# A change to a kernel

A Trainium2 kernel in Tile. Each change is traced through the code before it is run; then its result is given, and at the end why.

## The inputs

From the reference program:

~~~python
D_MODEL = 1024
BATCH = 1
SEQ = 256
DEPTH = 2
GRID_W = 64
NA_HEADS = 4
NA_HEAD_DIM = 64
NA_KH = 8
NA_KW = 16
NA_QB = 16
MLA_HEADS = 4
MLA_Q_LORA = 256
MLA_KV_LORA = 128
MLA_NOPE = 64
MLA_ROPE = 32
MLA_V = 64
GQA_HEADS = 8
GQA_KV_HEADS = 2
GQA_HEAD_DIM = 64
N_BRANCHES = 3
FFN_HIDDEN = -(-8 * D_MODEL // (3 * 256)) * 256
Q_BLOCK = 128
ROPE_THETA = 10000.0
AXIAL_THETA = 10000.0
NORM_EPS = 1e-6
N_MOD = 6
kernel_name = "hybrid_na_mla_gqa_encoder"
_drawn_inputs = setup_inputs
def setup_inputs(seed: int = 0) -> dict:
    key = jax.random.key(seed)
    ks = jax.random.split(key, 24)
    f32 = jnp.float32
    def w(k, shape, fan_in):
        return jax.random.normal(k, shape, f32) * fan_in ** -0.5
    def gain(k, shape):
        return 1.0 + 0.02 * jax.random.normal(k, shape, f32)
    L, D = DEPTH, D_MODEL
    return {
        "x": jax.random.normal(ks[0], (BATCH, SEQ, D), f32),
        "c": jax.random.normal(ks[1], (BATCH, D), f32),
        "ada_w": w(ks[2], (L, D, N_MOD * D), D),
        "ada_b": 0.02 * jax.random.normal(ks[3], (L, N_MOD * D), f32),
        "norm_mix_g": gain(ks[4], (L, D)),
        "norm_ffn_g": gain(ks[5], (L, D)),
        "w_in": w(ks[6], (L, D, _in_cols()), D),
        "na_rpb": 0.1 * jax.random.normal(ks[7], (L, NA_HEADS, 2 * NA_KH - 1, 2 * NA_KW - 1), f32),
        "mla_q_norm_g": gain(ks[8], (L, MLA_Q_LORA)),
        "mla_kv_norm_g": gain(ks[9], (L, MLA_KV_LORA)),
        "mla_w_uq": w(ks[10], (L, MLA_Q_LORA, MLA_HEADS * (MLA_NOPE + MLA_ROPE)), MLA_Q_LORA),
        "mla_w_ukv": w(ks[11], (L, MLA_KV_LORA, MLA_HEADS * (MLA_NOPE + MLA_V)), MLA_KV_LORA),
        "gqa_q_norm_g": gain(ks[12], (L, GQA_HEAD_DIM)),
        "gqa_k_norm_g": gain(ks[13], (L, GQA_HEAD_DIM)),
        "w_br_na": w(ks[14], (L, NA_HEADS * NA_HEAD_DIM, D), NA_HEADS * NA_HEAD_DIM),
        "w_br_mla": w(ks[15], (L, MLA_HEADS * MLA_V, D), MLA_HEADS * MLA_V),
        "w_br_gqa": w(ks[16], (L, GQA_HEADS * GQA_HEAD_DIM, D), GQA_HEADS * GQA_HEAD_DIM),
        "w_out": w(ks[17], (L, D, D), D),
        "ffn_w_gate_up": w(ks[18], (L, D, 2 * FFN_HIDDEN), D),
        "ffn_w_down": w(ks[19], (L, FFN_HIDDEN, D), FFN_HIDDEN),
        "final_norm_g": gain(ks[20], (D,)),
    }
def setup_inputs(seed=0):
    import zlib
    import numpy as np
    out = dict(_drawn_inputs(seed))
    spreads = {}
    factors = {'norm_mix_g': 6.47,
     'norm_ffn_g': 3.02,
     'na_rpb': 4.574,
     'mla_q_norm_g': 8.0,
     'mla_kv_norm_g': 8.0,
     'gqa_q_norm_g': 8.0,
     'gqa_k_norm_g': 8.0,
     'final_norm_g': 2.969}
    for name, (base, spread) in spreads.items():
        noise = np.random.default_rng([zlib.crc32(name.encode()), seed]).standard_normal(out[name].shape)
        drawn = base * np.exp(spread * noise) if base else spread * noise
        out[name] = __import__('jax').numpy.asarray(drawn.astype(out[name].dtype))
    for name, factor in factors.items():
        out[name] = (out[name] * factor).astype(out[name].dtype)
    return out
~~~

## The kernel

This version passes the check below. Parts that the changes do not touch are left out, as marked.

~~~python
from contextlib import ExitStack
import numpy as np
import concourse.bass as bass
import concourse.tile as tile
from concourse import mybir
from concourse._compat import with_exitstack
F32 = mybir.dt.float32
F32R = mybir.dt.float32r
AF = mybir.ActivationFunctionType
ALU = mybir.AluOpType
AX = mybir.AxisListType
P = 128
L = 2
S = 256
D = 1024
NT = S // P
KC = D // P
W = 64
EPS = 1e-6
NEG = -3.0e38
FF = 2816
FFC = FF // P
LAG = 4
DC = 9
DEF = 8
DH = 10
DM = 4
SD = 2
DO = 2
DG = 4
DN = 4
@with_exitstack
def encoder_kernel(ctx: ExitStack, tc: tile.TileContext, x, consts, cols, rows, ada_b, rpb, ada_w, w_in,
                   w_uq, w_ukv, w_na, w_mla, w_gqa, w_out, w_gu, w_dn, fng, out):
    nc = tc.nc
    cpool = ctx.enter_context(tc.tile_pool(name="cpool", bufs=1))
    act = ctx.enter_context(tc.tile_pool(name="act", bufs=2))
    rawp = ctx.enter_context(tc.tile_pool(name="rawp", bufs=5))
    spl = ctx.enter_context(tc.tile_pool(name="spl", bufs=7))
    s4p = ctx.enter_context(tc.tile_pool(name="s4p", bufs=12))
    s2p = ctx.enter_context(tc.tile_pool(name="s2p", bufs=2))
    tmp = ctx.enter_context(tc.tile_pool(name="tmp", bufs=6))
    ppl = ctx.enter_context(tc.tile_pool(name="ppl", bufs=4))
    modp = ctx.enter_context(tc.tile_pool(name="modp", bufs=2))
    smp = ctx.enter_context(tc.tile_pool(name="smp", bufs=4))
    psmm = ctx.enter_context(tc.tile_pool(name="psmm", bufs=4, space=bass.MemoryType.PSUM))
    pstp = ctx.enter_context(tc.tile_pool(name="pstp", bufs=3, space=bass.MemoryType.PSUM))
    pso = ctx.enter_context(tc.tile_pool(name="pso", bufs=1, space=bass.MemoryType.PSUM))
    uid = [0]
    def nm(s):
        uid[0] += 1
        return f"{s}_{uid[0]}"
    def t4(shape, dtype=F32):
        return s4p.tile(shape, dtype, tag="s4", name=nm("s4"))
    def t2(shape, dtype=F32):
        return tmp.tile(shape, dtype, tag="tm", name=nm("tm"))
    def sm(n):
        return smp.tile([P, n], F32, tag=f"sm{n}", name=nm("sm"))
    def tpb():
        return pstp.tile([P, 512], F32, tag="tp", name=nm("tp"))
    x_sb = cpool.tile([P, NT, D], F32, name="x_sb")
    NCOL = cols.shape[1]
    cols_sb = cpool.tile([P, NCOL], F32, name="cols_sb")
    nc.sync.dma_start(cols_sb, cols)
    NCON = consts.shape[1]
    con = cpool.tile([P, NCON], F32, name="con")
    nc.sync.dma_start(con, consts)
    o = 0
    axC = con[:, o:o + 128].rearrange("p (t d) -> p t d", t=NT); o += 128
    axS = con[:, o:o + 128].rearrange("p (t d) -> p t d", t=NT); o += 128
    mlC = con[:, o:o + 64].rearrange("p (t d) -> p t d", t=NT); o += 64
    mlS = con[:, o:o + 64].rearrange("p (t d) -> p t d", t=NT); o += 64
    mask = con[:, o:o + 64]; o += 64
    ident = con[:, o:o + P]; o += P
    ones = cpool.tile([P, 1], F32, name="ones")
    nc.vector.memset(ones, 1.0)
    onesr = cpool.tile([P, P], F32R, name="onesr")
    nc.vector.tensor_copy(onesr, ones.to_broadcast([P, P]))
    nhalf = cpool.tile([P, 8], F32, name="nhalf")
    nc.vector.memset(nhalf, -0.5)
    sc = cpool.tile([P, KC], F32, name="sc")
    nc.scalar.activation(sc, cols_sb[:, 0:KC], AF.Silu)
    def colp(l, kind, j0, n):
        base = KC + l * 64 + {"b": 0, "gm": 48, "gf": 56}[kind]
        return cols_sb[:, base + j0: base + j0 + n]
    def rstd_of(ms, n):
        r = sm(n)
        nc.gpsimd.tensor_tensor(out=r, in0=ms, in1=nhalf[:, 0:n], op=ALU.pow)
        return r
    mods = {}
    def col_mod(l, m, j0, n, acc):
        if (l, m) not in mods:
            mods[(l, m)] = modp.tile([P, KC], F32, tag=f"c{m}", name=nm("cm"))
        dst = mods[(l, m)][:, j0:j0 + n]
        ps = tpb()
        pv = ps.rearrange("p (j q) -> p j q", j=4)
        for j in range(n):
            nc.tensor.transpose(pv[:, j, :], acc[:, j * P:(j + 1) * P], ident)
        red = sm(4)[:, 0:n]
        nc.vector.tensor_reduce(out=red, in_=pv[:, 0:n, :], op=ALU.add, axis=AX.X)
        bcol = colp(l, "b", m * KC + j0, n)
        if m in (1, 4):
            r2 = sm(4)[:, 0:n]
            nc.vector.tensor_tensor(out=r2, in0=red, in1=bcol, op=ALU.add)
            g = colp(l, "gm" if m == 1 else "gf", j0, n)
            nc.vector.scalar_tensor_tensor(out=dst, in0=r2, scalar=1.0, in1=g, op0=ALU.add, op1=ALU.mult)
        else:
            nc.vector.tensor_tensor(out=dst, in0=red, in1=bcol, op=ALU.add)
    def ada_acc(acc, raw, kc0, nk):
        for j in range(nk):
            kc = kc0 + j
            if kc == 0:
                nc.vector.tensor_scalar_mul(acc, raw[:, j, :], sc[:, 0:1])
            else:
                nc.vector.scalar_tensor_tensor(out=acc, in0=raw[:, j, :], scalar=sc[:, kc:kc + 1], in1=acc,
                                               op0=ALU.mult, op1=ALU.add)
    def ada_quarter_load(l, m, q, u):
        c0 = m * D + q * 256
        raw = t4([P, 4, 256])
        nc.sync.dma_start(raw, ada_w[l, u * 512:(u + 1) * 512, c0:c0 + 256].rearrange("(k p) n -> p k n", p=P))
        return raw
    def ada_quarter_dve(l, ms, q, raws):
        accs = {m: modp.tile([P, 512], F32, tag="acc", name=nm("acc"))[:, 0:256] for m in ms}
        for kc in range(KC):
            for m in ms:
                ada_acc(accs[m], raws[(m, kc // 4)][:, kc % 4:kc % 4 + 1, :], kc, 1)
        for m in ms:
            col_mod(l, m, q * 2, 2, accs[m])
    def ada_quarter_pe(l, m, q, raws):
        if (l, m) not in mods:
            mods[(l, m)] = modp.tile([P, KC], F32, tag=f"c{m}", name=nm("cm"))
        ps = tpb()
        for kc in range(KC):
            nc.tensor.matmul(ps[0:1, 0:256], sc[:, kc:kc + 1], raws[(m, kc // 4)][:, kc % 4, :], start=(kc == 0),
                             stop=(kc == KC - 1))
        row = smp.tile([1, 256], F32, tag="row", name=nm("row"), bufs=1)
        nc.scalar.copy(row, ps[0:1, 0:256])
        pc = tpb()
        for j in range(2):
            nc.tensor.matmul(pc[:, j:j + 1], row[0:1, j * P:(j + 1) * P], ones[0:1, 0:1], start=True, stop=True)
        nc.vector.tensor_tensor(out=mods[(l, m)][:, q * 2:q * 2 + 2], in0=pc[:, 0:2],
                                in1=colp(l, "b", m * KC + q * 2, 2), op=ALU.add)
    def ada_units(l, m, hf, row):
        st = {}
        def unit(u):
            def go():
                if u == 0:
                    st["acc"] = modp.tile([P, 512], F32, tag="acc", name=nm("acc"))
                raw = rawp.tile([P, 2, 512], F32, tag="raw", name=nm("raw"))
                c0 = m * D + hf * 512
                nc.sync.dma_start(raw, ada_w[l, u * 256:(u + 1) * 256, c0:c0 + 512].rearrange("(k p) n -> p k n", p=P))
                ada_acc(st["acc"], raw, 2 * u, 2)
                if u == 3:
                    fin()
            return go
        def fin():
            acc = st["acc"]
            if not row:
                later(DG, lambda: col_mod(l, m, hf * 4, 4, acc))
                return
            if hf == 0:
                mods[(l, m)] = modp.tile([P, D], F32, tag="G", name=nm("G"), bufs=1)
            bb = t2([P, 512])
            c0 = m * D + hf * 512
            nc.sync.dma_start(bb, ada_b[l, c0:c0 + 512].partition_broadcast(P))
            ah, al = t2([P, 512], F32R), t2([P, 512], F32R)
            split_to(ah, al, acc)
            def b_():
                ps = tpb()
                nc.tensor.matmul(ps, onesr, ah, start=True, stop=False)
                nc.tensor.matmul(ps, onesr, al, start=False, stop=True)
                nc.vector.tensor_tensor(out=mods[(l, m)][:, hf * 512:(hf + 1) * 512], in0=ps, in1=bb, op=ALU.add)
            later(DG, b_)
        return [unit(u) for u in range(4)]
    def act_tiles():
        return (act.tile([P, KC, S], F32R, tag="hi", name=nm("hi")),
                act.tile([P, KC, S], F32R, tag="lo", name=nm("lo")))
    def split_to(hi_ap, lo_ap, src):
        nc.scalar.copy(hi_ap, src)
        nc.vector.tensor_tensor(out=lo_ap, in0=src, in1=hi_ap.bitcast(F32), op=ALU.subtract)
    def sumsq(t, hf, ss):
        junk = t2([P, 512])
        nc.scalar.activation(junk, x_sb[:, t, hf * 512:(hf + 1) * 512], AF.Square, scale=1.0 / 32.0,
                             accum_out=ss[:, hf:hf + 1])
    def x_rstd(t, ss):
        ms = sm(1)
        nc.gpsimd.tensor_scalar(out=ms, in0=ss[:, 0:1], scalar1=ss[:, 1:2], scalar2=EPS, op0=ALU.add, op1=ALU.add)
        return rstd_of(ms, 1)
    def x_scaled(t, r, hf):
        xs = t2([P, 512])
        nc.vector.tensor_scalar_mul(xs, x_sb[:, t, hf * 512:(hf + 1) * 512], r)
        return xs
    def transposed(xs):
        ps = tpb()
        pv = ps.rearrange("p (j q) -> p j q", j=4)
        for j in range(4):
            nc.tensor.transpose(pv[:, j, :], xs[:, j * P:(j + 1) * P], ident)
        return pv
    def modulate(t, kc0, n, xT, A, B, hT):
        full = t2([P, 512])
        fv = full.rearrange("p (j q) -> p j q", j=4)
        for j in range(n + 1):
            if j < n:
                kc = kc0 + j
                nc.scalar.activation(fv[:, j, :], xT[:, j, :], AF.Identity, scale=A[:, kc:kc + 1], bias=B[:, kc:kc + 1])
            if j >= 1:
                kc = kc0 + j - 1
                split_to(hT[0][:, kc, t * P:(t + 1) * P], hT[1][:, kc, t * P:(t + 1) * P], fv[:, j - 1, :])
    def norm(t, ss, A, B, hT):
        r = x_rstd(t, ss)
        xs = [x_scaled(t, r, hf) for hf in range(2)]
        def b_():
            for hf in range(2):
                modulate(t, hf * 4, 4, transposed(xs[hf]), A, B, hT)
        later(DN, b_)
    items = []
    state = {}
    def add(srcs, nk, n, mm, post=None, pre=()):
        items.append(dict(srcs=srcs, nk=nk, n=n, mm=mm, post=post, pre=list(pre)))
        return items[-1]
    def load_split(it):
        nk, n = it["nk"], it["n"]
        raw = rawp.tile([P, 2, 512], F32, tag="raw", name=nm("raw"))
        c = 0
        for src in it["srcs"]:
            w = src.shape[1]
            nc.sync.dma_start(raw[:, 0:nk, c:c + w], src.rearrange("(k p) n -> p k n", p=P))
            c += w
        if it.get("native"):
            it["w"] = raw
            return
        hi = spl.tile([P, 2, 512], F32R, tag="whi", name=nm("whi"))
        lo = spl.tile([P, 2, 512], F32R, tag="wlo", name=nm("wlo"))
        split_to(hi[:, 0:nk, 0:n], lo[:, 0:nk, 0:n], raw[:, 0:nk, 0:n])
        it["w"] = (hi, lo)
    def group(units_src, nkc, n, lhs, post, kc0=0, pres=None):
        ps = {}
        nu = (nkc + 1) // 2
        for u in range(nu):
            nk = min(2, nkc - 2 * u)
            def mm(t, it, u=u, nk=nk):
                if u == 0:
                    ps[t] = psmm.tile([P, 512], F32, tag="mm", name=nm("mm"))
                if it.get("native"):
                    for j in range(nk):
                        kc = 2 * u + j
                        nc.tensor.matmul(ps[t][:, 0:n], state["hF"][kc // 4][:, kc % 4, t * P:(t + 1) * P],
                                         it["w"][:, j, 0:n], start=(kc == 0), stop=(kc == nkc - 1))
                    return
                hi, lo = it["w"]
                for j in range(nk):
                    kc = 2 * u + j
                    first, last = kc == 0, kc == nkc - 1
                    nc.tensor.matmul(ps[t][:, 0:n], lhs(t, 0, kc), hi[:, j, 0:n], start=first, stop=False)
                    nc.tensor.matmul(ps[t][:, 0:n], lhs(t, 0, kc), lo[:, j, 0:n], start=False, stop=False)
                    nc.tensor.matmul(ps[t][:, 0:n], lhs(t, 1, kc), hi[:, j, 0:n], start=False, stop=last)
            pf = None
            if u == nu - 1:
                pf = lambda t: post(t, ps[t])
            add(units_src(u), nk, n, mm, pf)
    def lhs_of(T, off=0):
        return lambda t, part, kc: T[part][:, off + kc, t * P:(t + 1) * P]
    def kslice(w2d, c0, n):
        return lambda u: [w2d[u * 256:(u + 1) * 256, c0:c0 + n]]
    side = {}
    flush = set()
    cur = [0]
    deferred = []
    def later(k, fn):
        deferred.append((cur[0] + k, fn))
    def run_due(now):
        due = [f for d, f in deferred if d <= now]
        deferred[:] = [(d, f) for d, f in deferred if d > now]
        for f in due:
            f()
    def at(i, fn):
        side.setdefault(i, []).append(fn)
    ssn = {}
    def new_ss(key):
        ssn[key] = {t: smp.tile([P, 2], F32, tag="ss", name=nm("ss")) for t in range(NT)}
        return ssn[key]
    def layer(l):
# ... lines 283 to 285 left out
        i0 = len(items)
        def params():
            rw = cpool.tile([P, 512], F32, tag="rw", name=nm("rw"))
            nc.sync.dma_start(rw, rows[l].partition_broadcast(P))
            st["rw"] = rw
            for nme, g0 in (("q", 384), ("k", 448)):
                gC = cpool.tile([P, NT, 64], F32, tag=f"gC{nme}", name=nm("gC"))
                gS = cpool.tile([P, NT, 64], F32, tag=f"gS{nme}", name=nm("gS"))
# ... lines 294 to 303 left out
            st["kpe"] = cpool.tile([P, NT, 32], F32, tag="kpe", name=nm("kpe"))
            st["rq"] = cpool.tile([P, NT, 8], F32, tag="rq", name=nm("rq"))
        def na_bias():
            st["bias"] = []
            for t in range(NT):
# ... lines 309 to 319 left out
        def lazy(key, shape):
            if key not in st:
                st[key] = t4(shape)
            return st[key]
        win = w_in[l]
        def post_g1(t, ps):
# ... lines 326 to 339 left out
            nc.vector.scalar_tensor_tensor(out=cn[:, 256:384], in0=c[:, 256:384], scalar=r[:, 1:2], in1=rw[:, 256:384],
                                           op0=ALU.mult, op1=ALU.mult)
            def b_():
                tpt = tpb()
                tv = tpt.rearrange("p (j q) -> p j q", j=4)
# ... lines 345 to 359 left out
        def post_ga(t, ps):
            q = t2([P, 512])
            nc.scalar.copy(q, ps)
            def b_():
                tpt = tpb()
                tv = tpt.rearrange("p (j q) -> p j q", j=4)
                for j in range(4):
                    nc.tensor.transpose(tv[:, j, :], q[:, j * P:(j + 1) * P], ident)
                nc.scalar.copy(lazy("qkT", [P, 4, S])[:, :, t * P:(t + 1) * P], tv)
            later(DEF, b_)
        def rope64(dst, tmpv, xin, C, Sg, H):
            xv = xin.rearrange("p (h d) -> p h d", h=H)
            nc.vector.tensor_tensor(out=dst.rearrange("p (h d) -> p h d", h=H), in0=xv,
                                    in1=C.unsqueeze(1).to_broadcast([P, H, 64]), op=ALU.mult)
            x5 = xin.rearrange("p (h a b i) -> p h a b i", h=H, a=2, b=2)
            t5 = tmpv.rearrange("p (h a b i) -> p h a b i", h=H, a=2, b=2)
            s4 = Sg.rearrange("p (a b i) -> p a b i", a=2, b=2)
            for b in range(2):
                nc.vector.tensor_tensor(out=t5[:, :, :, b, :], in0=x5[:, :, :, 1 - b, :],
                                        in1=s4[:, :, b, :].unsqueeze(1).to_broadcast([P, H, 2, 16]), op=ALU.mult)
            nc.vector.tensor_tensor(out=dst, in0=dst, in1=tmpv, op=ALU.add)
        def post_gc(t, ps):
# ... lines 382 to 397 left out
            def b_():
                tpt = tpb()
                tv = tpt.rearrange("p (j q) -> p j q", j=4)
                for j in range(2):
                    nc.tensor.transpose(tv[:, j, :], rt[:, 256 + j * P:256 + (j + 1) * P], ident)
                if t == 0:
                    st["kcT"] = s2p.tile([P, 2, S], F32, tag="s2", name=nm("kcT"))
                nc.scalar.copy(st["kcT"][:, :, t * P:(t + 1) * P], tv[:, 0:2, :])
            later(DEF, b_)
        def post_gd(t, ps):
            q = t2([P, 512])
            nc.scalar.copy(q, ps)
            a = t2([P, 512])
            nc.scalar.activation(a, q, AF.Square, scale=0.125)
            ssq = sm(8)
            nc.vector.tensor_reduce(out=ssq, in_=a.rearrange("p (h d) -> p h d", h=8), op=ALU.add, axis=AX.X)
            ms = sm(8)
            nc.vector.tensor_scalar_add(ms, ssq, EPS)
            r = rstd_of(ms, 8)
            nc.gpsimd.tensor_scalar_mul(st["rq"][:, t, :], r, 0.125)
            rt = t2([P, 512])
            rope64(rt, a, q, st["gCq"][:, t, :], st["gSq"][:, t, :], 8)
            def b_():
                tpt = tpb()
                tv = tpt.rearrange("p (j q) -> p j q", j=4)
                for j in range(4):
                    nc.tensor.transpose(tv[:, j, :], rt[:, j * P:(j + 1) * P], ident)
                nc.scalar.copy(lazy("qcT", [P, 4, S])[:, :, t * P:(t + 1) * P], tv)
            later(DEF, b_)
        def heads_T(src, dst, t):
            tpt = tpb()
            tv = tpt.rearrange("p (j q) -> p j q", j=4)
            for h in range(4):
                nc.tensor.transpose(tv[0:96, h, :], src[:, h * 96:(h + 1) * 96], ident)
            nc.scalar.copy(dst[0:96, :, t * P:(t + 1) * P], tv[0:96, :, :])
        def post_uq(t, ps):
            q = t2([P, 384])
            nc.scalar.copy(q, ps[:, 0:384])
            qv = q.rearrange("p (h d) -> p h d", h=4)
            pe = qv[:, :, 64:96]
            a = t2([P, 2, 4, 32])
            nc.vector.tensor_tensor(out=a[:, 0], in0=pe, in1=mlC[:, t, :].unsqueeze(1).to_broadcast([P, 4, 32]),
                                    op=ALU.mult)
            for b in range(2):
                nc.vector.tensor_tensor(out=a[:, 1, :, b * 16:(b + 1) * 16], in0=pe[:, :, (1 - b) * 16:(2 - b) * 16],
                                        in1=mlS[:, t, b * 16:(b + 1) * 16].unsqueeze(1).to_broadcast([P, 4, 16]),
                                        op=ALU.mult)
            nc.vector.tensor_tensor(out=pe, in0=a[:, 0], in1=a[:, 1], op=ALU.add)
            later(DEF, lambda: heads_T(q, lazy("qmT", [P, 4, S]), t))
        def post_ukv(t, ps):
            pv = ps.rearrange("p (h u d) -> p h u d", h=4, u=2)
            if t == 0:
                st["vb"] = s2p.tile([P, NT, 256], F32, tag="s2", name=nm("vb"))
            k = t2([P, 384])
            kv = k.rearrange("p (h d) -> p h d", h=4)
            nc.scalar.copy(st["vb"][:, t, :].rearrange("p (h d) -> p h d", h=4), pv[:, :, 1, :])
            nc.scalar.copy(kv[:, :, 0:64], pv[:, :, 0, :])
            nc.vector.tensor_copy(kv[:, :, 64:96], st["kpe"][:, t, :].unsqueeze(1).to_broadcast([P, 4, 32]))
            later(DEF, lambda: heads_T(k, lazy("kmT", [P, 4, S]), t))
        hlhs = lambda t, part, kc: st["hT"][part][:, kc, t * P:(t + 1) * P]
        clhs = lambda off: (lambda t, part, kc: st["cT"][t][:, part, off + kc, :])
        group(kslice(win, 768, 416), 8, 416, hlhs, post_g1)
        group(kslice(win, 0, 512), 8, 512, hlhs, post_ga)
        iGC = len(items)
        group(lambda u: [win[u * 256:(u + 1) * 256, 512:768], win[u * 256:(u + 1) * 256, 1696:1952]], 8, 512, hlhs,
              post_gc)
        if l == 0:
            a, b = items[i0:i0 + 4], items[i0 + 4:i0 + 8]
            items[i0:i0 + 8] = [v for ab in zip(a, b) for v in ab]
            for v in items[i0:i0 + 8]:
                v["native"] = True
        group(lambda u: [w_uq[l]], 2, 384, clhs(0), post_uq)
        group(lambda u: [w_ukv[l]], 1, 512, clhs(2), post_ukv)
        iGD = len(items)
        group(kslice(win, 1184, 512), 8, 512, hlhs, post_gd)
        iG = len(items)
        st["gate"] = {}
        def post_gate(gi):
            def f(t, ps):
                if t == 0:
                    st["gate"][gi] = t4([P, NT, 512])
                nc.scalar.activation(st["gate"][gi][:, t, :], ps, AF.Tanh, scale=0.5)
            return f
        for gi in range(6):
            group(kslice(win, 1952 + gi * 512, 512), 8, 512, hlhs, post_gate(gi))
        iB = len(items)
        def attn_head(branch, h):
            d = {}
            hs = h % 4
            def s1():
                if branch == "na":
                    r0 = (h % 2) * 64
                    rows_ = slice(r0, r0 + 64)
                    q = lambda t: st["qkT"][rows_, h // 2, t * P:(t + 1) * P]
                    k = st["qkT"][rows_, 2 + h // 2, :]
                elif branch == "mla":
                    q = lambda t: st["qmT"][0:96, h, t * P:(t + 1) * P]
                    k = st["kmT"][0:96, h, :]
                else:
                    r0 = (h % 2) * 64
                    rows_ = slice(r0, r0 + 64)
# ... lines 499 to 504 left out
                pt = ppl.tile([P, NT, S], F32, tag="pp", name=nm("P"))
# ... lines 506 to 525 left out
                if hs == 0:
                    st["rs"] = smp.tile([P, NT, 4], F32, tag="rs", name=nm("rs"))
# ... lines 528 to 532 left out
            def s2():
                tp_ = tpb()
                tv = tp_.rearrange("p (k q) -> p k q", k=NT)
                for k in range(NT):
                    for t in range(NT):
                        nc.tensor.transpose(tv[:, k, t * P:(t + 1) * P], d["pt"][:, t, k * P:(k + 1) * P], ident)
                ptT = ppl.tile([P, NT, S], F32, tag="pp", name=nm("PT"))
                if h % 2 == 0:
                    nc.vector.tensor_copy(ptT, tv)
                else:
                    nc.scalar.copy(ptT, tv)
                d["ptT"] = ptT
            def s3():
                ptT = d["ptT"]
                if hs == 0:
                    st["o"] = pso.tile([P, 512], F32, tag="o", name=nm("o"))
                ov = st["o"].rearrange("p (t h d) -> p t h d", t=NT, h=4)
                for t in range(NT):
                    for k in range(NT):
                        if branch == "na":
                            v = st["gcv"][:, k, h * 64:(h + 1) * 64]
                        elif branch == "mla":
                            v = st["vb"][:, k, h * 64:(h + 1) * 64]
                        else:
                            v = st["gcv"][:, k, 384 + (h // 4) * 64:384 + (h // 4 + 1) * 64]
                        nc.tensor.matmul(ov[:, t, hs, :], ptT[:, k, t * P:(t + 1) * P], v, start=(k == 0),
                                         stop=(k == NT - 1))
                if hs == 3:
                    rc = smp.tile([P, NT, 4], F32, tag="rc", name=nm("rc"))
                    nc.vector.reciprocal(rc, d["rs"])
                    on = t2([P, 512])
                    nv = on.rearrange("p (t h d) -> p t h d", t=NT, h=4)
                    nc.vector.tensor_tensor(out=nv, in0=ov, in1=rc.unsqueeze(3).to_broadcast([P, NT, 4, 64]), op=ALU.mult)
                    if st.get("oT") is None:
                        st["oT"] = act_tiles()
                    def b_():
                        tp2 = tpb()
                        t2v = tp2.rearrange("p (j q) -> p j q", j=2)
                        for j in range(2):
                            for t in range(NT):
                                nc.tensor.transpose(t2v[:, j, t * P:(t + 1) * P],
                                                    on[:, t * 256 + j * P:t * 256 + (j + 1) * P], ident)
                        c0 = {"na": 0, "mla": 2, "gqa": 4 + 2 * (h // 4)}[branch]
                        split_to(st["oT"][0][:, c0:c0 + 2, :], st["oT"][1][:, c0:c0 + 2, :], t2v)
                    later(DO, b_)
            return s1, s2, s3
        tasks = [attn_head("na", h) for h in range(4)] + [attn_head("mla", h) for h in range(4)] \
            + [attn_head("gqa", h) for h in range(8)]
        s = iG
        span = (iB - 2) - s
        seq = []
        for i in range(len(tasks) + 2):
            for stage in range(3):
                if 0 <= i - stage < len(tasks):
                    seq.append(tasks[i - stage][stage])
        for i, f in enumerate(seq):
            at(s + (i * span) // len(seq), f)
        flush.add(i0)
        at(i0, params)
        at(i0 + 8, na_bias)
        st["m"] = {}
        def post_br(bi, cg):
            def f(t, ps):
                g = st["gate"][bi * 2 + cg][:, t, :]
                if bi == 0:
                    m = t2([P, 512])
                    st["m"][t] = m
                    nc.vector.scalar_tensor_tensor(out=m, in0=g, scalar=1.0, in1=ps, op0=ALU.add, op1=ALU.mult)
                    return
                m = st["m"][t]
                y = t2([P, 512])
                nc.vector.scalar_tensor_tensor(out=y, in0=g, scalar=1.0, in1=ps, op0=ALU.add, op1=ALU.mult)
                nc.gpsimd.tensor_tensor(out=m, in0=m, in1=y, op=ALU.add)
                if bi == 2:
                    if st.get("mT") is None:
                        st["mT"] = act_tiles()
                    def b_():
                        tpt = tpb()
                        tv = tpt.rearrange("p (j q) -> p j q", j=4)
                        for j in range(4):
                            nc.tensor.transpose(tv[:, j, :], m[:, j * P:(j + 1) * P], ident)
                        hi = st["mT"][0][:, cg * 4:cg * 4 + 4, t * P:(t + 1) * P]
                        lo = st["mT"][1][:, cg * 4:cg * 4 + 4, t * P:(t + 1) * P]
                        nc.scalar.mul(hi, tv, 0.5)
                        nc.vector.scalar_tensor_tensor(out=lo, in0=tv, scalar=0.5, in1=hi.bitcast(F32), op0=ALU.mult,
                                                       op1=ALU.subtract)
                    later(DM, b_)
            return f
# ... lines 621 to 626 left out
        def post_res(key, m, after, half=None):
            def f_(cg):
                def f(t, ps):
                    G = mods[(l, m)][:, cg * 512:(cg + 1) * 512]
                    xa = x_sb[:, t, cg * 512:(cg + 1) * 512]
                    y = t2([P, 512])
                    nc.vector.tensor_tensor(out=y, in0=ps, in1=G, op=ALU.mult)
                    nc.vector.tensor_tensor(out=xa, in0=xa, in1=y, op=ALU.add)
                    if key not in ssn:
                        new_ss(key)
                    sumsq(t, cg, ssn[key][t])
                    if cg == 1:
                        after(t)
                    elif half:
                        half(t)
                return f
            return f_
        def after_mix(t):
            if t == 0:
                st["h2T"] = act_tiles()
            norm(t, ssn[(l, "f")][t], mods[(l, 4)], mods[(l, 3)], st["h2T"])
# ... lines 648 to 656 left out
        def hid_out(gi, n, t, sgv, up):
            hd = t2([P, 512])
            nc.vector.tensor_tensor(out=hd[:, 0:n], in0=sgv, in1=up, op=ALU.mult)
            nj = n // P
            def b_():
                tpt = tpb()
                tv = tpt.rearrange("p (j q) -> p j q", j=4)
                for j in range(nj):
                    nc.tensor.transpose(tv[:, j, :], hd[:, j * P:(j + 1) * P], ident)
                ht = t4([P, 2, 4, P], F32R)
                st["hid"][(gi, t)] = ht
                split_to(ht[:, 0, 0:nj], ht[:, 1, 0:nj], tv[:, 0:nj])
            later(DH, b_)
        def post_gt(gi):
            def f(t, ps):
                sg = t2([P, 512])
                nc.scalar.activation(sg, ps, AF.Silu)
                st["sg"][(gi, t)] = sg
            return f
        def post_up(gi):
            return lambda t, ps: hid_out(gi, 512, t, st["sg"][(gi, t)], ps)
        def post_last(t, ps):
            sg = t2([P, 512])
            nc.scalar.activation(sg[:, 0:256], ps[:, 0:256], AF.Silu)
            hid_out(5, 256, t, sg[:, 0:256], ps[:, 256:512])
# ... lines 682 to 692 left out
                    s_["hT"] = act_tiles()
# ... lines 694 to 704 left out
        def half_ffn(t):
            if l + 1 == L:
                xg = ppl.tile([P, 512], F32, tag="pp", name=nm("xg"))
                nc.gpsimd.tensor_tensor(out=xg, in0=x_sb[:, t, 0:512], in1=state["fng"][:, 0:512], op=ALU.mult)
                state.setdefault("xg", {})[t] = xg
        dlhs = lambda t, part, kc: st["hid"][(kc // 4, t)][:, part, kc % 4, :]
        pr2 = post_res((l, "n"), 5, after_ffn, half_ffn)
        for cg in range(2):
            group(kslice(w_dn[l], cg * 512, 512), FFC, 512, dlhs, pr2(cg))
        iE = len(items)
        def spread(units, a, b):
            n = len(units)
            for i, f in enumerate(units):
                at(a + (i * (b - a)) // n, f)
        spread([f for m, row in ((2, True), (4, False), (3, False)) for hf in range(2) for f in ada_units(l, m, hf, row)],
               i0 + 24, iB + 4)
        un = [f for hf in range(2) for f in ada_units(l, 5, hf, True)]
        if l + 1 < L:
            un += [f for m in (1, 0) for hf in range(2) for f in ada_units(l + 1, m, hf, False)]
        else:
            def load_fng():
                f = t4([P, D])
                nc.sync.dma_start(f, fng.partition_broadcast(P))
                state["fng"] = f
            at(iF + 30, load_fng)
        spread(un, iF + 10, iD)
    state[0] = {"hT": None}
    ss0 = new_ss((0, "m"))
    for l in range(L):
        layer(l)
    xT0 = {}
    rawq = {}
    def first_a():
        for u in range(2):
            rawq[(1, u)] = ada_quarter_load(0, 1, 0, u)
        for t in range(NT):
            nc.sync.dma_start(x_sb[:, t, :], x[t * P:(t + 1) * P, :])
        for u in range(2):
            rawq[(0, u)] = ada_quarter_load(0, 0, 0, u)
        for t in range(NT):
            for hf in range(2):
                sumsq(t, hf, ss0[t])
            r = x_rstd(t, ss0[t])
            for hf in range(2):
                xT0[(t, hf)] = ppl.tile([P, 4, P], F32, tag="pp", name=nm("xT"))
                nc.scalar.copy(xT0[(t, hf)], transposed(x_scaled(t, r, hf)))
        state[0]["hT"] = act_tiles()
    def first_q(q):
        if q == 0:
            ada_quarter_dve(0, (1,), 0, rawq)
            ada_quarter_pe(0, 0, 0, rawq)
        else:
            raws = {(m, u): ada_quarter_load(0, m, q, u) for u in range(2) for m in (1, 0)}
            ada_quarter_dve(0, (1, 0), q, raws)
        A, B, hT = mods[(0, 1)], mods[(0, 0)], state[0]["hT"]
        if q % 2 == 0:
            state.setdefault("hF", []).append(spl.tile([P, 4, S], F32, tag="wlo" if q else "whi", name=nm("hF")))
        hF = state["hF"][q // 2]
        for j in range(2):
            kc = 2 * q + j
            for t in range(NT):
                nc.scalar.activation(hF[:, kc % 4, t * P:(t + 1) * P], xT0[(t, q // 2)][:, kc % 4, :], AF.Identity,
                                     scale=A[:, kc:kc + 1], bias=B[:, kc:kc + 1])
        k0 = (2 * q) % 4
        later(SD, lambda: split_to(hT[0][:, 2 * q:2 * q + 2, :], hT[1][:, 2 * q:2 * q + 2, :], hF[:, k0:k0 + 2, :]))
    def run_mm(t, i):
        it = items[i]
        it["mm"](t, it)
        if it["post"]:
            it["post"](t)
    def step(t, i):
        run_due(cur[0])
        run_mm(t, i)
        cur[0] += 1
    pend = []
    for i, it in enumerate(items):
        if i in flush:
            while pend:
                step(1, pend.pop(0))
        if i == 0:
            first_a()
            first_q(0)
        if i < 6 and i % 2 == 0:
            first_q(i // 2 + 1)
        for f in side.get(i, ()):
            f()
        load_split(it)
        if len(pend) >= LAG:
            step(1, pend.pop(0))
        step(0, i)
        pend.append(i)
        if i < 8:
            step(1, pend.pop(0))
    while pend:
        step(1, pend.pop(0))
    run_due(10 ** 9)
def _tables():
    f = np.float32
    t = np.arange(S)
    pos_t, pos_r, pos_c = t.astype(f), (t // W).astype(f), (t % W).astype(f)
    def cs(pos):
        half = 16
        inv = f(1.0) / (f(10000.0) ** (np.arange(half, dtype=f) / f(half)))
        ang = (pos[:, None] * inv[None, :]).astype(f)
        c, s = np.cos(ang).astype(f), np.sin(ang).astype(f)
        return np.concatenate([c, c], 1), np.concatenate([-s, s], 1)
# ... lines 811 to 814 left out
    def tok(a):
        return a.reshape(NT, P, -1).transpose(1, 0, 2).reshape(P, -1)
    q = np.arange(P) % W
    ws = np.clip(q - 8, 0, W - 16)
    kc = np.arange(W)
    valid = (kc[None, :] >= ws[:, None]) & (kc[None, :] < ws[:, None] + 16)
    mask = np.where(valid, 0.0, NEG).astype(f)
    return np.ascontiguousarray(np.concatenate([tok(axC), tok(axS), tok(mC), tok(mS), mask, np.eye(P, dtype=f)], 1),
# ... lines 823 to 825 left out
    def col(v):
        return v.reshape(-1, P).T
# ... lines 828 to 840 left out
def kernel(**inputs):
# ... lines 842 to 845 left out
    for name, arr in _layout(inputs):
        arr = np.ascontiguousarray(arr)
        arrays[f"in_{name}_dram"] = arr
        args.append(nc.dram_tensor(f"in_{name}_dram", arr.shape, mybir.dt.from_np(arr.dtype), kind="ExternalInput").ap())
    args.append(nc.dram_tensor("out_0_dram", (S, D), F32, kind="ExternalOutput").ap())
# ... lines 851 to 855 left out
~~~

## The check

Each version is built for the chip and then run in the instruction-level simulator with its race detector on. The run must end, and the outputs must be finite and agree with the reference within bounds. A version can fail by a data race, a semaphore race, a deadlock, NaN or inf, wrong values, a read of memory that it has not written, or a refusal by the build. The simulator fills memory that was never written with NaN and refuses most reads of bytes that still belong to an earlier tile. Tile gives a tile its slot at its first write; tiles of one tag take their slots in the order in which the code first writes them, while other ready work may be reordered; a deadlock over slots is found when the kernel is built.

## Change 1, to the kernel above

~~~diff
--- before.py
+++ after.py
@@ -25,7 +25,6 @@
 DEF = 8
 DH = 10
 DM = 4
-SD = 2
 DO = 2
 DG = 4
 DN = 4
@@ -62,6 +61,8 @@
     NCOL = cols.shape[1]
     cols_sb = cpool.tile([P, NCOL], F32, name="cols_sb")
     nc.sync.dma_start(cols_sb, cols)
+    for t in range(NT):
+        nc.sync.dma_start(x_sb[:, t, :], x[t * P:(t + 1) * P, :])
     NCON = consts.shape[1]
     con = cpool.tile([P, NCON], F32, name="con")
     nc.sync.dma_start(con, consts)
@@ -114,32 +115,6 @@
             else:
                 nc.vector.scalar_tensor_tensor(out=acc, in0=raw[:, j, :], scalar=sc[:, kc:kc + 1], in1=acc,
                                                op0=ALU.mult, op1=ALU.add)
-    def ada_quarter_load(l, m, q, u):
-        c0 = m * D + q * 256
-        raw = t4([P, 4, 256])
-        nc.sync.dma_start(raw, ada_w[l, u * 512:(u + 1) * 512, c0:c0 + 256].rearrange("(k p) n -> p k n", p=P))
-        return raw
-    def ada_quarter_dve(l, ms, q, raws):
-        accs = {m: modp.tile([P, 512], F32, tag="acc", name=nm("acc"))[:, 0:256] for m in ms}
-        for kc in range(KC):
-            for m in ms:
-                ada_acc(accs[m], raws[(m, kc // 4)][:, kc % 4:kc % 4 + 1, :], kc, 1)
-        for m in ms:
-            col_mod(l, m, q * 2, 2, accs[m])
-    def ada_quarter_pe(l, m, q, raws):
-        if (l, m) not in mods:
-            mods[(l, m)] = modp.tile([P, KC], F32, tag=f"c{m}", name=nm("cm"))
-        ps = tpb()
-        for kc in range(KC):
-            nc.tensor.matmul(ps[0:1, 0:256], sc[:, kc:kc + 1], raws[(m, kc // 4)][:, kc % 4, :], start=(kc == 0),
-                             stop=(kc == KC - 1))
-        row = smp.tile([1, 256], F32, tag="row", name=nm("row"), bufs=1)
-        nc.scalar.copy(row, ps[0:1, 0:256])
-        pc = tpb()
-        for j in range(2):
-            nc.tensor.matmul(pc[:, j:j + 1], row[0:1, j * P:(j + 1) * P], ones[0:1, 0:1], start=True, stop=True)
-        nc.vector.tensor_tensor(out=mods[(l, m)][:, q * 2:q * 2 + 2], in0=pc[:, 0:2],
-                                in1=colp(l, "b", m * KC + q * 2, 2), op=ALU.add)
     def ada_units(l, m, hf, row):
         st = {}
         def unit(u):
@@ -175,9 +150,9 @@
     def act_tiles():
         return (act.tile([P, KC, S], F32R, tag="hi", name=nm("hi")),
                 act.tile([P, KC, S], F32R, tag="lo", name=nm("lo")))
-    def split_to(hi_ap, lo_ap, src):
+    def split_to(hi_ap, lo_ap, src, eng=None):
         nc.scalar.copy(hi_ap, src)
-        nc.vector.tensor_tensor(out=lo_ap, in0=src, in1=hi_ap.bitcast(F32), op=ALU.subtract)
+        (eng or nc.vector).tensor_tensor(out=lo_ap, in0=src, in1=hi_ap.bitcast(F32), op=ALU.subtract)
     def sumsq(t, hf, ss):
         junk = t2([P, 512])
         nc.scalar.activation(junk, x_sb[:, t, hf * 512:(hf + 1) * 512], AF.Square, scale=1.0 / 32.0,
@@ -226,27 +201,18 @@
             w = src.shape[1]
             nc.sync.dma_start(raw[:, 0:nk, c:c + w], src.rearrange("(k p) n -> p k n", p=P))
             c += w
-        if it.get("native"):
-            it["w"] = raw
-            return
         hi = spl.tile([P, 2, 512], F32R, tag="whi", name=nm("whi"))
         lo = spl.tile([P, 2, 512], F32R, tag="wlo", name=nm("wlo"))
-        split_to(hi[:, 0:nk, 0:n], lo[:, 0:nk, 0:n], raw[:, 0:nk, 0:n])
+        split_to(hi[:, 0:nk, 0:n], lo[:, 0:nk, 0:n], raw[:, 0:nk, 0:n], nc.gpsimd if it.get("pool") else nc.vector)
         it["w"] = (hi, lo)
-    def group(units_src, nkc, n, lhs, post, kc0=0, pres=None):
+    def group(units_src, nkc, n, lhs, post, bank=None):
         ps = {}
         nu = (nkc + 1) // 2
         for u in range(nu):
             nk = min(2, nkc - 2 * u)
             def mm(t, it, u=u, nk=nk):
                 if u == 0:
-                    ps[t] = psmm.tile([P, 512], F32, tag="mm", name=nm("mm"))
-                if it.get("native"):
-                    for j in range(nk):
-                        kc = 2 * u + j
-                        nc.tensor.matmul(ps[t][:, 0:n], state["hF"][kc // 4][:, kc % 4, t * P:(t + 1) * P],
-                                         it["w"][:, j, 0:n], start=(kc == 0), stop=(kc == nkc - 1))
-                    return
+                    ps[t] = bank(t) if bank else psmm.tile([P, 512], F32, tag="mm", name=nm("mm"))
                 hi, lo = it["w"]
                 for j in range(nk):
                     kc = 2 * u + j
@@ -458,18 +424,18 @@
         clhs = lambda off: (lambda t, part, kc: st["cT"][t][:, part, off + kc, :])
         group(kslice(win, 768, 416), 8, 416, hlhs, post_g1)
         group(kslice(win, 0, 512), 8, 512, hlhs, post_ga)
-        iGC = len(items)
         group(lambda u: [win[u * 256:(u + 1) * 256, 512:768], win[u * 256:(u + 1) * 256, 1696:1952]], 8, 512, hlhs,
-              post_gc)
+              post_gc, bank=(lambda t: tpb() if t else pso.tile([P, 512], F32, tag="o", name=nm("o"))) if l == 0 else None)
         if l == 0:
-            a, b = items[i0:i0 + 4], items[i0 + 4:i0 + 8]
-            items[i0:i0 + 8] = [v for ab in zip(a, b) for v in ab]
-            for v in items[i0:i0 + 8]:
-                v["native"] = True
+            g = [items[i0 + 4 * j:i0 + 4 * j + 4] for j in range(3)]
+            for v in g[2]:
+                v["pool"] = True
+            items[i0:i0 + 12] = [v for abc in zip(*g) for v in abc]
+            group(kslice(win, 1184, 512), 8, 512, hlhs, post_gd)
         group(lambda u: [w_uq[l]], 2, 384, clhs(0), post_uq)
         group(lambda u: [w_ukv[l]], 1, 512, clhs(2), post_ukv)
-        iGD = len(items)
-        group(kslice(win, 1184, 512), 8, 512, hlhs, post_gd)
+        if l > 0:
+            group(kslice(win, 1184, 512), 8, 512, hlhs, post_gd)
         iG = len(items)
         st["gate"] = {}
         def post_gate(gi):
@@ -588,8 +554,8 @@
         for i, f in enumerate(seq):
             at(s + (i * span) // len(seq), f)
         flush.add(i0)
-        at(i0, params)
-        at(i0 + 8, na_bias)
+        at(i0 + (7 if l == 0 else 0), params)
+        at(i0 + (12 if l == 0 else 8), na_bias)
         st["m"] = {}
         def post_br(bi, cg):
             def f(t, ps):
@@ -733,40 +699,56 @@
     for l in range(L):
         layer(l)
     xT0 = {}
-    rawq = {}
-    def first_a():
-        for u in range(2):
-            rawq[(1, u)] = ada_quarter_load(0, 1, 0, u)
-        for t in range(NT):
-            nc.sync.dma_start(x_sb[:, t, :], x[t * P:(t + 1) * P, :])
-        for u in range(2):
-            rawq[(0, u)] = ada_quarter_load(0, 0, 0, u)
+    def first_x():
+        xT = act.tile([P, KC, S], F32, tag="lo", name=nm("xT"))
+        for hf in range(2):
+            xT0[hf] = xT[:, hf * 4:hf * 4 + 4, :]
         for t in range(NT):
             for hf in range(2):
                 sumsq(t, hf, ss0[t])
             r = x_rstd(t, ss0[t])
             for hf in range(2):
-                xT0[(t, hf)] = ppl.tile([P, 4, P], F32, tag="pp", name=nm("xT"))
-                nc.scalar.copy(xT0[(t, hf)], transposed(x_scaled(t, r, hf)))
+                nc.scalar.copy(xT0[hf][:, :, t * P:(t + 1) * P], transposed(x_scaled(t, r, hf)))
         state[0]["hT"] = act_tiles()
-    def first_q(q):
-        if q == 0:
-            ada_quarter_dve(0, (1,), 0, rawq)
-            ada_quarter_pe(0, 0, 0, rawq)
-        else:
-            raws = {(m, u): ada_quarter_load(0, m, q, u) for u in range(2) for m in (1, 0)}
-            ada_quarter_dve(0, (1, 0), q, raws)
+        mods[(0, 1)] = modp.tile([P, KC], F32, tag="c1", name=nm("cm"))
+        mods[(0, 0)] = modp.tile([P, KC], F32, tag="c0", name=nm("cm"))
+    def first_loads(q):
+        raws = []
+        for v in range(4):
+            raw = t4([P, 2, 2, 256])
+            for mi, m in enumerate((1, 0)):
+                c0 = m * D + q * 256
+                nc.sync.dma_start(raw[:, :, mi, :], ada_w[0, v * 256:(v + 1) * 256, c0:c0 + 256].rearrange(
+                    "(k p) n -> p k n", p=P))
+            raws.append(raw.rearrange("p k m n -> p k (m n)"))
+        return raws
+    def first_q(q, raws):
+        acc = modp.tile([P, 512], F32, tag="acc", name=nm("acc"))
+        for v in range(4):
+            ada_acc(acc, raws[v], 2 * v, 2)
+        pv = tpb().rearrange("p (j q) -> p j q", j=4)
+        for j in range(4):
+            nc.tensor.transpose(pv[:, j, :], acc[:, j * P:(j + 1) * P], ident)
+        red = sm(4)
+        nc.vector.tensor_reduce(out=red, in_=pv, op=ALU.add, axis=AX.X)
+        k0 = 2 * q
         A, B, hT = mods[(0, 1)], mods[(0, 0)], state[0]["hT"]
-        if q % 2 == 0:
-            state.setdefault("hF", []).append(spl.tile([P, 4, S], F32, tag="wlo" if q else "whi", name=nm("hF")))
-        hF = state["hF"][q // 2]
+        r2 = sm(2)
+        nc.vector.tensor_tensor(out=r2, in0=red[:, 0:2], in1=colp(0, "b", KC + k0, 2), op=ALU.add)
+        nc.vector.scalar_tensor_tensor(out=A[:, k0:k0 + 2], in0=r2, scalar=1.0, in1=colp(0, "gm", k0, 2), op0=ALU.add,
+                                       op1=ALU.mult)
+        nc.vector.tensor_tensor(out=B[:, k0:k0 + 2], in0=red[:, 2:4], in1=colp(0, "b", k0, 2), op=ALU.add)
+        full = t2([P, 2, S])
         for j in range(2):
-            kc = 2 * q + j
-            for t in range(NT):
-                nc.scalar.activation(hF[:, kc % 4, t * P:(t + 1) * P], xT0[(t, q // 2)][:, kc % 4, :], AF.Identity,
-                                     scale=A[:, kc:kc + 1], bias=B[:, kc:kc + 1])
-        k0 = (2 * q) % 4
-        later(SD, lambda: split_to(hT[0][:, 2 * q:2 * q + 2, :], hT[1][:, 2 * q:2 * q + 2, :], hF[:, k0:k0 + 2, :]))
+            kc = k0 + j
+            xv = xT0[q // 2][:, kc % 4, :]
+            nc.scalar.activation(hT[0][:, kc, :], xv, AF.Identity, scale=A[:, kc:kc + 1], bias=B[:, kc:kc + 1])
+            nc.vector.tensor_scalar(out=full[:, j, :], in0=xv, scalar1=A[:, kc:kc + 1], scalar2=B[:, kc:kc + 1],
+                                    op0=ALU.mult, op1=ALU.add)
+        for j in range(2):
+            kc = k0 + j
+            nc.vector.tensor_tensor(out=hT[1][:, kc, :], in0=full[:, j, :], in1=hT[0][:, kc, :].bitcast(F32),
+                                    op=ALU.subtract)
     def run_mm(t, i):
         it = items[i]
         it["mm"](t, it)
@@ -782,10 +764,11 @@
             while pend:
                 step(1, pend.pop(0))
         if i == 0:
-            first_a()
-            first_q(0)
-        if i < 6 and i % 2 == 0:
-            first_q(i // 2 + 1)
+            raws = first_loads(0)
+            first_x()
+            first_q(0, raws)
+        elif i < 12 and i % 3 == 0:
+            first_q(i // 3, first_loads(i // 3))
         for f in side.get(i, ()):
             f()
         load_split(it)
@@ -793,7 +776,7 @@
             step(1, pend.pop(0))
         step(0, i)
         pend.append(i)
-        if i < 8:
+        if i < 12:
             step(1, pend.pop(0))
     while pend:
         step(1, pend.pop(0))
~~~

### Trace

1. Hunks in order.
- `SD` removed.
- `x_sb` loads move to the top.
- `ada_quarter_load/dve/pe` removed (tags s4, acc, tp, row).
- `split_to` gains `eng`.
- `load_split`: native path gone; "pool" items subtract on GpSimd.
- `group`: `bank` argument, native matmuls gone.
- Layer 0: the gc group accumulates in pso tag o (t=0) and pstp tag tp (t=1). Groups g1, ga, gc are interleaved over items 0..11; gd moves before uq and ukv.
- `params` at item 7, `na_bias` at item 12 for l=0.
- `first_x`: `xT` in act tag lo; `first_loads`: four s4 tiles per quarter; `first_q`: acc, tp, sm4, sm2, tm; writes `hT` directly.
- Main loop: `first_q` at i=0,3,6,9; immediate t=1 step for i<12.

2. Operands. The GpSimd subtract reads `raw` and `hi.bitcast(F32)` and writes `lo`, all SBUF, so no PSUM access. Its output is F32R; the Trainium skill does not say whether GpSimd may write that dtype. This stays open. `nc.scalar.activation(hT[0][:, kc, :], ...)` writes F32R from ScalarE with two [P,1] fp32 pointers. `tensor_scalar` has two fp32 pointer scalars of one dtype, as required.

3. Shapes. `raw[:, :, mi, :]` is [P,2,256]; the source is 256 rows by 256 columns, "(k p) n" gives [P,2,256]. After "p k (m n)", columns 0..255 are m=1 and 256..511 are m=0. `ada_acc(acc, raws[v], 2*v, 2)` covers kc 0..7 with rows v*256+k*128+p = kc*128+p. `red[:,0:2]` is scale, with bias `colp(0,"b",KC+k0,2)`; `red[:,2:4]` is shift, with `colp(0,"b",k0,2)`. These match `col_mod` for m=1 and m=0.

4. Availability of `hT`. Item i=3u+g uses kc 2u, 2u+1. `first_q(u)` runs at i=3u before `load_split` and `step`, writing kc 2u, 2u+1 of hi and lo for all 256 tokens. i=0: kc 0,1; i=6: kc 4,5; i=9: kc 6,7. `xT0[q//2][:, kc%4, :]` is `xT[:, kc, :]`, fully written by `first_x`. The lo part is `full - hi`, so hi+lo equals `full` up to rounding of lo, even if the two affine forms round differently.

5. Tag lo, bufs=2. `xT` takes one slot, `hT[1]` the other. `xT` is last read in `first_q(3)`; the next lo tile is `oT`, much later. The alternation shifts by one slot but the live count of hi and lo afterwards is equal. Size is unchanged, 8*256*4 = 8 KiB.

6. PSUM, psmm bufs=4. g1 and ga take two banks each at items 0 and 1; released after posts at items 9 and 10. gc t=0 holds the pso slot until `post_gc(0)` at item 11; the next "o" tile is in attention. gc t=1 holds one tp slot from item 2 to item 11, leaving two to rotate. Could a tp tile wait on the held one? Slots come from a free pool; tp users in that window are `first_q(1..3)` (freed by `tensor_reduce`), and deferred work. Steps count two per item: item 9 is cur 18, 19, item 11 is 22, 23. With `DC = 9` and `DEF = 8`, deferred transposes arrive after cur 23. The lines using DC are left out. The held bank therefore does not starve anything. gd at item 12 needs mm slots freed by the reads in `post_g1` and `post_ga`.

7. `params` at 7 precedes `post_g1` at item 9, which reads `rw`. `na_bias` at 12 precedes attention at iG=18. Group `gd` is items 12..15, uq 16, ukv 17.

8. Deferred `cT`. `clhs` reads `st["cT"][t]`, set in the partly left-out `b_` of `post_g1`. If delayed by DC: t=0 due 27, t=1 due 28. After item 11, cur=24 and `pend` is empty. Items 12..15 run t=0 only at cur 24..27, `pend` reaches 4. Item 16: step(1,12) at cur 28, then step(0,16) at 29. `run_due` has met 27 and 28, so uq finds `cT`. In the old order uq followed gc; the move of gd supplies the delay here.

9. Tag tm, bufs=6, is now crowded. Trace allocations with deferred readers. cur 18, 19: `post_g1` for t=0,1 (tiles `c`, `cn`; `cn` presumably read by `b_`, lines left out). cur 20, 21: `post_ga` `q` twice, read at 28, 29. cur 22, 23: `post_gc` `rt` twice, read at 30, 31, plus whatever temporaries the left-out lines take. If `cn` is a t2 tile, then by cur 23 the held set is c0, c1, cn0, cn1, q0, q1, rt0 and then `post_gc(1)` needs rt1 plus temporaries: at least eight tiles in code order for six slots. `rope64(dst, tmpv, ...)` needs `tmpv` live alongside `dst`, but in `post_gc` both are slices of `rt`. The allocation lines are left out, so the count cannot be closed from them.

10. Does the overflow deadlock, or can deferred readers run early? The transposes of cn0 need only cn0, `ident` and a tp slot; other ready work may be reordered. tp tiles are first written in code order; tp tiles before that `b_` are those of `first_x` and `first_q(0..3)` and the gc t=1 accumulator, all already written. Two tp slots are free. Its split writes `cT`, an s4 or similar tile, in tag order; of the earlier s4 tiles the `first_loads` raws are already released, and beside `gcv` and the `na_bias` tiles the 12 slots leave room. So the scheduler can run the deferred reader, free cn0, and let `post_gc(1)` proceed. No cycle shows.

11. cur 27: `post_gd(0)` at item 15 takes `q`, `a`, `rt` in tm while ga `q0,q1` and gc `rt0,rt1` are pending in code, 7 plus cn1 and c1. Their readers are tp tiles in order g1 t0 (27), g1 t1, ga t0, ga t1, gc t0, gc t1; none depends on `post_gd`. Destinations `qkT` (s4) and `kcT` (s2) are obtainable: s4 has 12 slots and the `na_bias` tiles come earlier in order. Again resolved by reordering. `st["rq"]`, `gCq` exist since item 7.

12. s4 pressure: four raws per quarter, 4 KiB each, as before. spl: each item now takes whi and wlo from item 0, consumed in the same trip for i<12. Removing `hF` and `row` frees space; tag sm2 adds little. Removed blocks held no manual waits; Tile generates them.

13. Bank safety: the gc t=1 tile is its own live tile, so transposes with first_mm clear other banks only. Its group starts with `start=first` at kc=0. `post_gc` reading `ps` from either pool has the same [P,512] shape.

14. Precision: g1 and ga in layer 0 go from native fp32 to the three-term split used by every other group; the dropped lo*lo term is the same size as elsewhere.

15. Weighing. No certain fault was found. Possible ones, in order of meeting: a build refusal of the GpSimd F32R write, then a slot deadlock in tm around cur 22..27, which step 10 resolves through reorderable readers. The riskiest new access is the uq read of `st["cT"][t]`, closed by `group(kslice(win, 1184, 512), ...)` placed before it, and the long-held `tpb()` accumulator, closed by bufs=3. The forecast is a pass, with moderate confidence.

Verdict before the run: it passes the check (chance of passing: 62 in 100).

### Result

The version read memory that it had not written, or went out of bounds.

~~~text
RuntimeError: Attempt to read data for sbuf tensor s4_232_982 (id: 207) accessed memory that's potentially conflicting with
  - s4_93_476 (line 53, id: 92)
~~~

## Trying a fix

The message reports a read of `s4_232_982` (id 207) on bytes that belong to `s4_93_476` (id 92), so part of the read tile was unwritten. It is likely `qmT` or `kmT`, the other likely a late ada load. Moving `gd` ahead puts uq and ukv at items 16 and 17 with `iG` = 18. Their t=1 steps run at cur 36 and 38, and `DEF` = 8 defers their halves to 44 and 46, in items 24 and 25. The first MLA `s1` is entry 9 of 48, at item 18 + 9*22//48 = 22, before cur 40, and `k` spans both halves. The old order gave 36 and 38, in time. With the attention schedule left as it is, a repair must write both halves by cur 39. A delay of 1 does so; restoring the order would run uq before `cT`. The other attention inputs are in time.

~~~diff
--- before.py
+++ after.py
@@ -410,5 +410,5 @@
                                         op=ALU.mult)
             nc.vector.tensor_tensor(out=pe, in0=a[:, 0], in1=a[:, 1], op=ALU.add)
-            later(DEF, lambda: heads_T(q, lazy("qmT", [P, 4, S]), t))
+            later(1 if l == 0 else DEF, lambda: heads_T(q, lazy("qmT", [P, 4, S]), t))
         def post_ukv(t, ps):
             pv = ps.rearrange("p (h u d) -> p h u d", h=4, u=2)
@@ -420,5 +420,5 @@
             nc.scalar.copy(kv[:, :, 0:64], pv[:, :, 0, :])
             nc.vector.tensor_copy(kv[:, :, 64:96], st["kpe"][:, t, :].unsqueeze(1).to_broadcast([P, 4, 32]))
-            later(DEF, lambda: heads_T(k, lazy("kmT", [P, 4, S]), t))
+            later(1 if l == 0 else DEF, lambda: heads_T(k, lazy("kmT", [P, 4, S]), t))
         hlhs = lambda t, part, kc: st["hT"][part][:, kc, t * P:(t + 1) * P]
         clhs = lambda off: (lambda t, part, kc: st["cT"][t][:, part, off + kc, :])
~~~

The t=1 halves are now traced at cur 37 and 39, both before item 22 begins at cur 40, so every MLA read follows its writes. Layer 1 keeps its old order and delay. The `tm` tiles of uq and ukv get earlier readers, and `qmT` precedes `qcT` in s4, with no added tile. Remaining risks are a slot deadlock from the new `tp` order, or a value or race fault in the rest of the change that this read hid. Chance of passing: 83 in 100.

The patched version passed the check.

The run confirms that the early MLA reads were the fault and that no other one shows; the patched version was not run on a chip. The patch cures it: both t=1 halves are placed before the first read. It gives up most of the deferral before the layer 0 transposes of uq and ukv. For uq a delay of 3 would also fall due at cur 39. Naming `s4_93` a late ada load rests on left-out lines of `params`, and that the restored order would run uq before `cT` rests on left-out lines that use `DC`. The message alone does not tell `qmT` from `kmT`.

## Why change 1 failed

The rule comes from the code and the check: `later` and `at` fix program order, a read placed before its write does not wait for it, and the simulator refuses most reads of bytes that still belong to an earlier tile. Before the change, the last of these writes fell due just ahead of MLA head 0. Nothing but this count of steps protected the read.

A chip would read stale bytes and compute wrong scores (not run).

The trace in hindsight. Step 8 checked what uq needs ("the move of gd supplies the delay here") but not what reads the products of uq and ukv. Step 7 held both numbers, "attention at iG=18" and "uq 16, ukv 17", but did not ask whether the unchanged attention schedule still found its inputs written. No step evaluated `at(s + (i * span) // len(seq), f)` against the due times of `heads_T`. Step 15 cited the moved gd group as closing a risk; that move caused the fault.

Step 12 is false in part: `hF` shared tags whi and wlo at the same 4 KiB, so removing it frees no space; only `row` does.

The two possible faults of step 15, the GpSimd F32R write and the crowding of tag tm around cur 22..27, are also in the patched version and did not fail its build or simulation. The F32R write on a chip is not run.

To carry over. When a change reorders producer groups in a kernel whose writes are deferred by step counters, compute the step of the last deferred write (t=1 included) of each group whose items shift, those only pushed back included, and compare it with the step at which the first consumer of that write is traced.
